# A change to a kernel

A Trainium2 kernel in raw Bass. Each change is traced through the code before it is run; then its result is given, and at the end why.

## The inputs

From the reference program:

~~~python
D_MODEL = 1024
BATCH = 1
SEQ = 2048
DEPTH = 1
DEC_BATCH = 8
DEC_SEQ = 8
PAST_LEN = 16384
PAGE_SIZE = 128
MIX_WIDTH = D_MODEL
POOL_WIDTH = MIX_WIDTH // 2
SSM_WIDTH = MIX_WIDTH - POOL_WIDTH
POOL_WINDOWS = (2, 4, 8, 16)
N_POOL_GROUPS = len(POOL_WINDOWS)
POOL_GROUP = POOL_WIDTH // N_POOL_GROUPS
POOL_BUF = max(POOL_WINDOWS) - 1
SSM_GROUP = 16
N_SSM_GROUPS = SSM_WIDTH // SSM_GROUP
SSM_STATE = 64
DT_MIN = 1e-3
DT_MAX = 1e-1
N_EXPERT_GROUPS = 4
EXPERTS_PER_GROUP = 4
N_EXPERTS = N_EXPERT_GROUPS * EXPERTS_PER_GROUP
EXPERT_TOP_K = 2
EXPERT_HIDDEN = 256
N_MOD = 6
EPS = 1e-6
kernel_name = 'hybrid_pool_s5_hmoe_adaln_step'
~~~

The reference program's inputs, by name, type and shape:

~~~text
x_prompt: float32 [1, 2048, 1024]
x_sample: float32 [8, 8, 1024]
c_prompt: float32 [1, 1024]
c_sample: float32 [8, 1024]
state_pool: float32 [1, 8, 15, 512]
state_ssm_re: float32 [1, 8, 32, 64]
state_ssm_im: float32 [1, 8, 32, 64]
w_ada: float32 [1, 1024, 6144]
b_ada: float32 [1, 6144]
norm1_g: float32 [1, 1024]
w_in: float32 [1, 1024, 1024]
pool_w: float32 [1, 4, 128, 128]
pool_scale: float32 [1, 512]
ssm_a_re: float32 [1, 32, 64]
ssm_a_im: float32 [1, 32, 64]
ssm_log_dt: float32 [1, 32]
ssm_b_re: float32 [1, 32, 64, 16]
ssm_b_im: float32 [1, 32, 64, 16]
ssm_c_re: float32 [1, 32, 16, 64]
ssm_c_im: float32 [1, 32, 16, 64]
ssm_d: float32 [1, 32, 16]
glu_w: float32 [1, 512, 512]
glu_b: float32 [1, 512]
w_out: float32 [1, 1024, 1024]
norm2_g: float32 [1, 1024]
router_w1: float32 [1, 1024, 4]
router_b1: float32 [1, 4]
router_w2: float32 [1, 4, 1024, 4]
router_b2: float32 [1, 4, 4]
exp_w_gate: float32 [1, 16, 1024, 256]
exp_w_up: float32 [1, 16, 1024, 256]
exp_w_down: float32 [1, 16, 256, 1024]
final_norm_g: float32 [1024]
~~~

## The kernel

This version passes the check below. Parts that the changes do not touch are left out, as marked.

~~~python
from contextlib import ExitStack
import numpy as np
import concourse.bass as bass
from concourse import mybir
F32 = mybir.dt.float32
F32R = mybir.dt.float32r
I32 = mybir.dt.int32
BF16 = mybir.dt.bfloat16
ALU = mybir.AluOpType
ACT = mybir.ActivationFunctionType
AX_X = mybir.AxisListType.X
P = 128
D = 1024
KD = D // P
HALF = D // 2
QH = HALF // P
TP = 2048
NSEQ = 8
# ... lines 19 to 22 left out
BLK = 512
NBLK = TP // BLK
TPB = BLK // P
STEP = 8
# ... lines 27 to 29 left out
G = 32
GH = 16
NS = 64
PAIRS = G // 2
# ... lines 34 to 41 left out
CR = 32
MAXT = (2 * TOK + NE * (P - 1)) // P // 2 * 2
class Chain:
    def __init__(self, eng, sem):
        self.eng, self.sem, self.base, self.n = eng, sem, 0, 0
    def link(self, ins):
        self.n += 1
        ins.then_inc(self.sem, 1)
        self.eng.wait_ge(self.sem, self.base + self.n)
class Core:
# ... lines 52 to 56 left out
    def sb(self, stack, name, shape, dt=F32):
        size = 2 if dt == BF16 else 4
        for n in shape[1:]:
            size *= n
        at, full = self.top, f"{self.stage}_{name}"
        self.top = at + (size + 31) // 32 * 32
        assert self.top <= SBUF_BYTES, (full, self.top)
        stack.callback(self.release, at)
        self.where[name] = at
        return self.nc.alloc_sbuf_tensor_at(full, shape, dt, offset=at)
    def over(self, name, shape, base, dt=F32, skip=0):
        return self.nc.alloc_sbuf_tensor_at(f"{self.stage}_{name}", shape, dt, offset=self.where[base] + skip)
# ... lines 69 to 104 left out
CP = 2
NCK = PAIRS // CP
CHUNKS_PER_BLOCK = NCK // NBLK
ADA2_W = D
ADA2_N = 4 * D // ADA2_W
CW = ADA2_W // 4
def front(k, a, T, u_pool, u_ssm, mod_d, mix_d, vb_d, cl_d, kk_d):
# ... lines 112 to 114 left out
    with ExitStack() as st:
        cT = k.sb(st, "cT", [P, KD, CR])
        w_hi = k.sb(st, "w_hi", [P, KD, D], F32R)
        w_lo = k.sb(st, "w_lo", [P, KD, D], F32R)
# ... lines 119 to 121 left out
        raw1 = [k.over(f"raw1_{i}", [P, 2 * D], ("hT_hi", "hT_hi", "hT_lo", "hT_lo")[i], skip=i % 2 * (HP // 2))
                for i in range(4)]
        wraw = [k.over(f"wraw_{h}", [P, KD, BLK], ("hT_hi", "hT_lo")[h], skip=HP) for h in range(2)]
        xraw = k.sb(st, "xraw", [P, TPB, D])
        hf = k.sb(st, "hf", [P, 2, BLK])
        c_sb = k.over("c_sb", [ROWS, D], "hf")
        ust = k.sb(st, "ust", [P, 2, BLK])
# ... lines 129 to 135 stand in the diff
        CL = k.sb(st, "CLst", [P, 2, CP, (STEP + 1) * GH])
        zu = k.sb(st, "zu", [P, 2, BUF + BLK])
        zw = k.sb(st, "zw", [P, 2, BUF + BLK])
        b1 = k.over("b1", [P, BLK], "zw")
        pooled = k.sb(st, "pooled", [P, BLK])
        arow = k.over("arow", [PAIRS, 3, P], "pooled")
        dtrow = k.over("dtrow", [PAIRS, 4], "pooled", skip=3 * P * 4)
# ... lines 143 to 145 left out
        b2 = k.sb(st, "b2", [P, 2, CW])
        modA = k.sb(st, "modA", [P, BLK])
# ... lines 148 to 155 stand in the diff
        n1col = k.sb(st, "n1col", [P, KD])
        pscale = k.sb(st, "pscale", [P, QH])
# ... lines 158 to 164 left out
        psX = k.ps(st, "psX", [P, 2, BLK])
        psC = k.ps(st, "psC", [P, BLK])
        names = ("c_in", "tab_in", "c3_in", "b3_in", "d3_in", "pw_in", "small_in", "b2_in0", "b2_in1",
# ... lines 168 to 174 stand in the diff
        raw2_in = [k.sem(f"fr_raw2_in{i}") for i in range(2)]
        w_in = [k.sem(f"fr_w_in{i}") for i in range(2)]
        ust_out = [k.sem(f"fr_ust_out{i}") for i in range(2)]
        tst_out = [k.sem(f"fr_tst_out{i}") for i in range(2)]
        x_s = a["x_sample"].rearrange("b t d -> (b t) d")
        NA = KD
# ... lines 181 to 187 stand in the diff
            return FILL0 + 2 * c + 1
        def t_steps(m):
            return (2 * (m - 3), 2 * (m - 3) + 1) if 3 <= m <= 6 else ()
        with nc.Block() as block:
            @block.sync
            def _(sp):
# ... lines 194 to 196 left out
                sp.dma_start(c_sb[1:ROWS, :], a["c_sample"]).then_inc(s["c_in"], 16)
# ... lines 198 to 203 stand in the diff
                    sp.dma_start(raw1[t % 4][:], ada[t, :, 0:2 * D]).then_inc(raw1_in[t % 4], 16)
                for t in range(4):
                    ada_first(t)
                for c in range(4):
                    sp.dma_start(b1[CR * c:CR * c + CR, :], a["b_ada"][:, c * BLK:(c + 1) * BLK].broadcast_to([CR, BLK])
                                 ).then_inc(s["small_in"], 16)
                sp.dma_start(n1col[:], a["norm1_g"][0].rearrange("(k p) -> p k", p=P),
                             allow_slow_non_contiguous=True).then_inc(s["small_in"], 16)
                sp.dma_start(xraw[:], a["x_prompt"][0, 0:BLK, :].rearrange("(j p) d -> p j d", p=P)
# ... lines 213 to 230 stand in the diff
                    if n >= 2:
                        sp.wait_ge(s["ada2_mm"], n - 1)
                    sp.dma_start(raw2[:, n % 2, :], ada[t, :, c0:c0 + ADA2_W]).then_inc(raw2_in[n % 2], 16)
                def bias_second(j):
                    if j >= 2:
                        sp.wait_ge(s["a2_ev"], j - 1)
                    for c in range(4):
                        c0 = 2 * D + j * ADA2_W + c * CW
                        sp.dma_start(b2[CR * c:CR * c + CR, j % 2, :], a["b_ada"][:, c0:c0 + CW].broadcast_to([CR, CW])
                                     ).then_inc(s[f"b2_in{j % 2}"], 16)
                def mod_store(j):
                    sp.wait_ge(s["a2_ev"], j + 1)
                    for c in range(4):
                        c0 = 2 * D + j * ADA2_W + c * CW
                        sp.dma_start(mod_d[:, c0:c0 + CW], modrow[CR * c:CR * c + ROWS, j % 2, :]).then_inc(s[f"mod_out{j % 2}"], 16)
                def vb_store(c):
                    f = vb_fill(c)
                    sp.wait_ge(s["x_evac"], f + 1)
                    sp.dma_start(vb_d[:, :, c * CP:(c + 1) * CP, :],
                                 tst[:, f % 2, :].rearrange("p (i k n) -> p i k n", i=2, k=CP)).then_inc(tst_out[f % 2], 16)
# ... lines 251 to 258 stand in the diff
                def pool_store(b, q):
                    sp.wait_ge(s["p_evac"], 4 * b + q + 1)
                    sp.dma_start(mix_d[q * P:(q + 1) * P, b * BLK:(b + 1) * BLK], pst[:]).then_inc(s["p_out"], 16)
                def x_load(b):
# ... lines 263 to 266 left out
                    else:
# ... lines 268 to 274 stand in the diff
                for b in range(NBLK):
                    for m in range(KD):
                        sp.wait_ge(s["u_evac"], 8 * b + m + 1)
                        if m >= QH:
                            c0 = NSEQ + b * (BLK // STEP)
                            sp.dma_start(u_ssm[(m - QH) * P:(m - QH + 1) * P, :, c0:c0 + BLK // STEP],
# ... lines 281 to 302 left out
                sp.wait_ge(s["tail_ok"], 1 + QH * NBLK)
                sp.dma_start(u_pool[:, 0:BUF].rearrange("(q p) j -> p q j", p=P), tail[:]).then_inc(s["tail_out"], 16)
                mod_store(ADA2_N - 1)
                kk_store(NCK - 1)
# ... lines 307 to 315 left out
                sp.wait_ge(s["cl_out"], 16 * NCK)
# ... lines 317 to 323 stand in the diff
            def _(pool):
# ... lines 325 to 330 stand in the diff
                pool.iota(cnt_i[:], [[1, 16]], base=1, channel_multiplier=0).then_inc(s["cnt_i_ok"], 1)
                pool.memset(tail[:], 0.0).then_inc(s["tail_ok"], 1)
                pool.wait_ge(s["tail_ok"], 1)
                for b in range(NBLK):
                    for q, w in enumerate(WINDOWS):
# ... lines 336 to 339 left out
                        pool.tensor_copy(tail[:, q, :], u[:, BLK:BLK + BUF]).then_inc(s["tail_ok"], 1)
# ... lines 341 to 348 left out
                        if b == 0:
                            if q == 0:
                                pool.wait_ge(s["cnt_ok"], 1)
                            h = BUF + 16
                            pool.tensor_tensor(zc[:, BUF:h], zc[:, BUF:h], cnt[:, q, :], ALU.mult).then_inc(s["pool_step"], 1)
# ... lines 354 to 357 left out
                        pool.wait_ge(s["tail_ok"], n + 2)
# ... lines 359 to 361 left out
            def _(pe):
                idt = k.ident
# ... lines 364 to 380 left out
                def turn(b, t, rows, tiles):
# ... lines 382 to 385 left out
                    for j in range(tiles):
                        mm = pe.transpose(psT[:, t % 2, j * P:j * P + rows], xraw[0:rows, j, t * P:(t + 1) * P],
                                          idt[0:rows, 0:rows])
                    mm.then_inc(s["t_done"], 1)
                def product(b, m):
# ... lines 391 to 396 left out
                    for t in range(KD):
                        mm = matmul3(pe, psM[:, m % 2, :], w_hi[:, t, m * P:(m + 1) * P], w_lo[:, t, m * P:(m + 1) * P],
                                     hT_hi[:, b % 2, t, :], hT_lo[:, b % 2, t, :], t == 0, t == KD - 1)
                    mm.then_inc(s["mm_done"], 1)
                def fill(f):
                    if f >= 2:
                        pe.wait_ge(s["x_evac"], f - 1)
                    return psX[:, f % 2, :]
                def vb_turn(c):
                    x = fill(vb_fill(c))
                    pe.wait_ge(s["wb_ready"], c + 1)
                    for i in range(2):
                        for j in range(CP):
                            mm = pe.transpose(x[:, (i * CP + j) * P:(i * CP + j + 1) * P], WB[:, i, j, :], idt[:])
                    mm.then_inc(s["x_fill"], 1)
# ... lines 412 to 426 stand in the diff
                        pe.wait_ge(s["pw_in"], 32)
# ... lines 428 to 434 left out
                for t in range(KD):
                    mm = pe.transpose(psC[:, t * ROWS:(t + 1) * ROWS], cs[:, t * P:(t + 1) * P], idt[0:ROWS, 0:ROWS])
# ... lines 437 to 440 left out
                pe.wait_ge(s["dt_row"], 1)
# ... lines 442 to 447 stand in the diff
                    turn(0, t, P, TPB)
                pe.wait_ge(s["mod_sb"], 1)
                for q in range(4):
                    mm = pe.transpose(psC[:, q * P:(q + 1) * P], modA[:, q * P:(q + 1) * P], idt[:])
# ... lines 452 to 463 stand in the diff
                        ada_second(8 * b + m)
                        if m in VB_AT:
                            vb_turn(2 * b + VB_AT[m])
                        if m in POOL_AT:
                            pooled_product(b, POOL_AT[m])
                        if m in KK_AT:
                            kk_product(2 * b + KK_AT[m])
# ... lines 471 to 477 left out
                for n in range(2):
                    c = slice(n * BLK, (n + 1) * BLK)
                    for t in range(KD):
                        mm = matmul3(pe, psM[0:TS, n, :], hT_hi[:, NBLK % 2, t, 0:TS], hT_lo[:, NBLK % 2, t, 0:TS],
                                     w_hi[:, t, c], w_lo[:, t, c], t == 0, t == KD - 1)
# ... lines 483 to 489 left out
            def _(act):
                def norm(b, rows, tiles):
                    act.wait_ge(s["x_in"], 16 * b + 16)
                    for j in range(tiles):
                        if 4 * b + j:
                            act.wait_ge(s["sq"], 4 * b + j)
                        act.activation(junk[0:rows, :], xraw[0:rows, j, :], ACT.Square, accum_out=ss[0:rows, j:j + 1]
                                       ).then_inc(s["sq"], 1)
                    act.wait_ge(s["ms"], b + 1)
                    act.activation(ss[0:rows, 2 * TPB:2 * TPB + tiles], ss[0:rows, TPB:TPB + tiles],
# ... lines 500 to 506 left out
                def evac(b, m):
                    act.wait_ge(s["mm_done"], 8 * b + m + 1)
                    if m < QH:
                        if 4 * b + m >= 2:
                            act.wait_ge(s["pooled_ok"], 4 * b + m - 1)
                        act.copy(zu[:, m % 2, BUF:], psM[:, m % 2, :]).then_inc(s["u_evac"], 1)
                    else:
                        if 2 * b + (m - QH) // 2:
# ... lines 515 to 525 stand in the diff
                    if n:
                        act.wait_ge(s["p_out"], 16 * n)
                    else:
                        act.wait_ge(s["pw_in"], 32)
                    act.activation(pst[:], psC[:], ACT.Copy, scale=pscale[:, q:q + 1]).then_inc(s["p_evac"], 1)
                act.wait_ge(s["c_in"], 32)
# ... lines 532 to 537 stand in the diff
                norm(0, P, TPB)
                act.wait_ge(s["modt_sb"], 4)
                for t in range(KD):
                    modulate(0, t)
                for h in range(2):
                    act.wait_ge(w_in[h], 16)
# ... lines 544 to 552 stand in the diff
                        if m == 1:
                            if b + 1 < NBLK:
                                norm(b + 1, P, TPB)
# ... lines 556 to 570 stand in the diff
                act.wait_ge(ust_out[0], 16 * 2 * NBLK)
                act.copy(ust[:, 0, 0:QH * TS], psT[:, 0, 0:QH * TS]).then_inc(s["u_evac"], 1)
                act.wait_ge(ust_out[1], 16 * 2 * NBLK)
                act.copy(ust[:, 1, 0:QH * TS].rearrange("p (m s c) -> p m s c", m=QH, s=STEP),
# ... lines 575 to 577 left out
            def _(dve):
# ... lines 579 to 630 left out
                def more_powers():
                    m = 1
                    while m < STEP:
                        bc = [PW[:, i, m:m + 1, :].broadcast_to([P, m, PAIRS]) for i in range(2)]
# ... lines 635 to 647 left out
                    tt(S[14], S[14], S[15], ALU.add)
                    ch.link(tt(S[16], S[16], S[17], ALU.subtract))
# ... lines 650 to 662 stand in the diff
                        dve.wait_ge(s["x_fill"], vb_fill(c - 1) + 1)
                    n = CP * STEP * GH
                    t = [t4[:, j, 0:n].rearrange("p (k t h) -> p k t h", k=CP, h=GH) for j in range(4)]
                    pb = [PW[:, i, 0:STEP, ks].rearrange("p t k -> p k t").unsqueeze(3).broadcast_to([P, CP, STEP, GH])
                          for i in range(2)]
                    bb = [Bb[:, i, ks].unsqueeze(2).broadcast_to([P, CP, STEP, GH]) for i in range(2)]
                    wo = [WB[:, i].rearrange("p k (t h) -> p k t h", h=GH) for i in range(2)]
                    cmul(wo[0], wo[1], pb[0], pb[1], bb[0], bb[1], t)
                    dve.sem_inc(s["wb_ready"], 1)
                def cl_chunk(c):
                    ks = slice(c * CP, (c + 1) * CP)
                    if c:
# ... lines 675 to 681 stand in the diff
                    cb = [C[:, i, ks].unsqueeze(2).broadcast_to([P, CP, STEP + 1, GH]) for i in range(2)]
                    co = [CL[:, i].rearrange("p k (t h) -> p k t h", h=GH) for i in range(2)]
                    cmul(co[0], co[1], pb[0], pb[1], cb[0], cb[1], t, neg_i=True)
                    dve.sem_inc(s["cl_ready"], 1)
# ... lines 686 to 693 stand in the diff
                        dst = (ph[:, j, 0, :], ph[:, j, 1, :])
                        cmul(dst[0], dst[1], src[0], src[1], src[0], src[1], S[16:20])
                        unit(dst[0], dst[1], S[16], S[17])
                def normalise(b, rows, tiles):
                    dve.wait_ge(s["sq"], 4 * b + tiles)
                    ts(ss[0:rows, TPB:TPB + tiles], ss[0:rows, 0:tiles], 1.0 / D, EPS, ALU.mult, ALU.add
                       ).then_inc(s["ms"], 1)
                    dve.wait_ge(s["rt"], b + 1)
                    dve.reciprocal(ss[0:rows, 3 * TPB:3 * TPB + tiles],
                                   ss[0:rows, 2 * TPB:2 * TPB + tiles]).then_inc(s["rstd"], 1)
                    dve.wait_ge(s["rstd"], b + 1)
                    for j in range(tiles):
                        ins = ts(xraw[0:rows, j, :], xraw[0:rows, j, :], ss[0:rows, 3 * TPB + j:3 * TPB + j + 1], None,
                                 ALU.mult)
                    ins.then_inc(s["xn_done"], 1)
                def split(b, t, w):
                    dve.wait_ge(s["hf_done"], 8 * b + t + 1)
                    hi, lo = hT_hi[:, b % 2, t, 0:w], hT_lo[:, b % 2, t, 0:w]
                    dve.tensor_copy(hi, hf[:, t % 2, 0:w]).then_inc(s["hi_done"], 1)
# ... lines 713 to 718 stand in the diff
                        tt(w_lo[:, 2 * j:2 * j + 2, c], wraw[h][:, 2 * j:2 * j + 2, :],
                           w_hi[:, 2 * j:2 * j + 2, c].bitcast(F32), ALU.subtract).then_inc(s["w_l"], 1)
                def mod_row(j):
                    dve.wait_ge(s["ada2_mm"], KD * (j + 1))
                    dve.wait_ge(s[f"b2_in{j % 2}"], 64 * (j // 2 + 1))
                    if j >= 2:
                        dve.wait_ge(s[f"mod_out{j % 2}"], 64 * (j // 2))
# ... lines 726 to 732 stand in the diff
                exp(dtrow[:, 2:4], dtrow[:, 0:2], [sm[0:PAIRS, j, 0:2] for j in (20, 21, 22)],
                    sm[0:PAIRS, 23, 0:2].bitcast(I32))
                dve.tensor_copy(arow[:, 2, :].rearrange("k (g p) -> k g p", g=2),
                                dtrow[:, 2:4].unsqueeze(2).broadcast_to([PAIRS, 2, NS])).then_inc(s["dt_row"], 1)
                dve.wait_ge(s["cnt_i_ok"], 1)
                ch.link(dve.tensor_copy(cnt[:, QH, :], cnt_i[:]))
                for q, w in enumerate(WINDOWS):
                    ins = ts(cnt[:, q, :], cnt[:, QH, :], float(w), None, ALU.min)
                ch.link(ins)
                dve.reciprocal(cnt[:, 0:QH, :], cnt[:, 0:QH, :]).then_inc(s["cnt_ok"], 1)
                dve.wait_ge(s["x_evac"], 1)
# ... lines 744 to 749 left out
                mc = psC[:].rearrange("p (q c r) -> p c q r", c=4, r=CR)
                for c in range(2):
                    dve.tensor_copy(B1[:, 4 * c:4 * c + 4, :], mc[:, c, :, 0:ROWS]).then_inc(s["modt_sb"], 1)
                for c in range(2):
                    stt(out=A1[:, 4 * c:4 * c + 4, :], in0=mc[:, 2 + c, :, 0:ROWS], scalar=1.0,
                        in1=n1col[:, 4 * c:4 * c + 4].unsqueeze(2).broadcast_to([P, 4, ROWS]),
                        op0=ALU.add, op1=ALU.mult).then_inc(s["modt_sb"], 1)
# ... lines 757 to 763 stand in the diff
                for b in range(NBLK):
# ... lines 765 to 776 left out
                    for t in range(KD):
                        if b + 1 == NBLK:
# ... lines 779 to 781 left out
                            tt(h, ps, A1[:, t, 1:ROWS].unsqueeze(2).broadcast_to([P, NSEQ, LSEQ]), ALU.mult
                               ).then_inc(s["hs"], 1)
                            dve.wait_ge(s["hs"], t + 1)
                            tt(h, h, B1[:, t, 1:ROWS].unsqueeze(2).broadcast_to([P, NSEQ, LSEQ]), ALU.add
# ... lines 786 to 796 left out
def mixers(k, a, o, T_, u_pool, u_ssm, mix_d, g_d, vb_d, cl_d, kk_d):
# ... lines 798 to 800 left out
    with ExitStack() as st:
        U = k.sb(st, "U", [P, G, NCH])
        H = k.sb(st, "H", [P, 2, PAIRS, NCH + 1])
# ... lines 804 to 806 left out
        CL = k.sb(st, "CL", [P, 2, PAIRS, (STEP + 1) * GH])
# ... lines 808 to 825 left out
        psX = k.ps(st, "psX", [P, 4, BLK])
# ... lines 827 to 833 left out
        order = ["hist", "h0", "np_s", "np_p"] + [f"V{i}" for i in range(2 * PAIRS)] + \
            [f"Y{i}" for i in range(G)] + ["fin_p", "fin_s"]
        at = {n: i for i, n in enumerate(order)}
        with nc.Block() as block:
            @block.sync
            def _(sp):
                for i in range(STEP):
                    sp.dma_start(U[i * GH:(i + 1) * GH, :, :],
                                 u_ssm[:, STEP - 1 - i, :].rearrange("(g h) c -> h g c", h=GH)).then_inc(s["u_in"], 16)
# ... lines 843 to 854 left out
                sp.dma_start(pscale[:], a["pool_scale"][0].rearrange("(q p) -> p q", p=P),
                             allow_slow_non_contiguous=True).then_inc(s["pw_in"], 16)
                for i in range(2):
                    sp.dma_start(CL[:, i], cl_d[:, i]).then_inc(s["cl_in"], 16)
                sp.wait_ge(s["t_zero"], 1)
                for i in range(STEP):
                    t = STEP - 1 - i
                    sp.dma_start(T[i * GH:(i + 1) * GH, :, t * GH:P], kk_d[:, :, 0:P - t * GH]).then_inc(s["t_in"], 16)
# ... lines 863 to 865 left out
            def _(pool):
# ... lines 867 to 869 left out
                pool.wait_ge(s["x_evac"], at["hist"] + 1)
# ... lines 871 to 883 left out
            def _(pe):
                idt = k.ident
                def slot(n):
                    i = at[n]
                    if i >= 4:
                        pe.wait_ge(s["x_evac"], i - 3)
# ... lines 890 to 903 left out
                mm.then_inc(s["x_fill"], 1)
# ... lines 905 to 908 left out
                mm.then_inc(s["x_fill"], 1)
# ... lines 910 to 913 left out
                mm.then_inc(s["x_fill"], 1)
# ... lines 915 to 917 left out
                mm.then_inc(s["x_fill"], 1)
                pe.wait_ge(s["u_in"], 16 * STEP)
                pe.wait_ge(s["vb_in"], 32)
                for p in range(PAIRS):
                    for i in range(2):
# ... lines 923 to 926 left out
                        mm.then_inc(s["x_fill"], 1)
# ... lines 928 to 932 left out
                for g in range(G):
                    p, g2 = divmod(g, 2)
# ... lines 935 to 940 left out
                    mm.then_inc(s["x_fill"], 1)
# ... lines 942 to 944 left out
                mm.then_inc(s["x_fill"], 1)
# ... lines 946 to 949 left out
                mm.then_inc(s["x_fill"], 1)
            @block.scalar
            def _(act):
                def evac(n, out, rows=P, w=BLK, func=None, f=None):
                    i = at[n]
                    act.wait_ge(s["x_fill"], i + 1)
# ... lines 956 to 958 left out
                    (act.activation(out, x, func) if func else act.copy(out, x)).then_inc(s["x_evac"], 1)
# ... lines 960 to 964 left out
                act.wait_ge(s["x_evac"], at["np_p"] + 1)
                act.dma_start(o["pool_s"][0, :, BUF - LSEQ:BUF, :], nprow[:, 0, :]).then_inc(s["np_out"], 16)
                act.dma_start(o["pool_p"][0, 0], nprow[0:BUF, 1, :]).then_inc(s["np_out"], 16)
                for p in range(PAIRS):
                    for i in range(2):
                        n = at[f"V{2 * p + i}"]
                        act.wait_ge(s["x_fill"], n + 1)
                        act.copy(vs[:, i, p, :], psX[:, n % 4, 0:NSEQ])
                        act.copy(H[:, i, p, NSEQ + 1:NCH + 1], psX[:, n % 4, NSEQ:NCH]).then_inc(s["x_evac"], 1)
# ... lines 974 to 982 left out
                for g in range(G):
# ... lines 984 to 986 left out
                    act.wait_ge(s["x_evac"], at[f"Y{g}"] + 1)
# ... lines 988 to 991 left out
                act.wait_ge(s["x_evac"], at["fin_s"] + 1)
# ... lines 993 to 998 left out
                for u in range(2):
                    act.wait_ge(y_out[u], 16 * (G // 2))
                    act.wait_ge(p_out[u], 32)
            @block.vector
            def _(dve):
# ... lines 1004 to 1022 left out
                dve.wait_ge(s["x_evac"], at["h0"] + 1)
                for i in range(2):
                    dve.tensor_copy(H[:, i, :, 0:NSEQ].rearrange("p k b -> p b k"), h0[:, i])
                    ins = dve.memset(H[:, i, :, NSEQ:NSEQ + 1], 0.0)
                ins.then_inc(s["h_head"], 1)
                n0, PER = ch.n, 8
                with dve.Fori(0, PAIRS - 1, 2) as p0:
                    ch.base, ch.n = p0 * (PER // 2) + n0, 0
                    dve.wait_ge(s["x_evac"], p0 * 2 + (at["V3"] + 1))
# ... lines 1032 to 1059 left out
                for i in range(2):
                    ins = tt(fin_s[:, i], fin_t[:, i], vs[:, i].rearrange("p k b -> p b k"), ALU.add)
                ins.then_inc(s["fin_ok"], 1)
def glu(k, a, g_d, mix_d, wo_hi, wo_lo):
    nc = k.nc
    k.stage = "glu"
    CB = BLK // STEP
    with ExitStack() as st:
# ... lines 1068 to 1085 left out
        with nc.Block() as block:
            def g_load(sp, b, u, w):
                c0 = b * CB + NSEQ if w == BLK else 0
                for q in range(QH):
                    sp.dma_start(gf[:, u, q, 0:w].rearrange("p (s c) -> p s c", s=STEP),
                                 g_d[q * P:(q + 1) * P, :, bass.ds(c0, w // STEP)]).then_inc(g_in[u], 16)
            @block.sync
            def _(sp):
# ... lines 1094 to 1096 left out
                sp.dma_start(gb[:], a["glu_b"][0].rearrange("(q p) -> p q", p=P),
                             allow_slow_non_contiguous=True).then_inc(gb_in, 16)
# ... lines 1099 to 1118 left out
            def _(act):
                act.wait_ge(gw_in, 16)
                act.copy(gw_hi[:], gw[:]).then_inc(gw_h, 1)
                def split_hi(b):
# ... lines 1123 to 1126 left out
                    act.copy(g_hi[:, u, :, 0:w], gf[:, b % 3, :, 0:w]).then_inc(ghi, 1)
                split_hi(0)
                act.wait_ge(gb_in, 16)
                for b in range(NBLK + 1):
                    u, w = b % 2, BLK if b < NBLK else TS
                    for m in range(QH):
                        if m == 1 and b < NBLK:
                            split_hi(b + 1)
                        if m == 3 and b < WP:
                            act.wait_ge(wraw_in[b % 2], 16 * (b // 2 + 1))
                            act.copy(wo_hi[:, :, b * BLK // 2:(b + 1) * BLK // 2], wraw[:, b % 2]).then_inc(wo_h, 1)
# ... lines 1138 to 1189 left out
def out_projection(k, a, mod_d, mix_d, acc_d, x2s_d, h2_d, wo_hi, wo_lo, lg):
# ... lines 1191 to 1193 left out
    with ExitStack() as st:
# ... lines 1195 to 1221 left out
        LAST = NT - 1
        mixv = mix_d.rearrange("(k p) n -> p k n", p=P)
        x_s = a["x_sample"].rearrange("b t d -> (b t) d")
        with nc.Block() as block:
            @block.sync
            def _(sp):
                def load_mix(t, u):
                    c0 = t * P if isinstance(t, int) else sp.snap(t * P)
                    sp.dma_start(mixf[:, u], mixv[:, :, bass.ds(c0, P)]).then_inc(m_in[u], 16)
                def load_x(t, u):
                    c0 = t * P if isinstance(t, int) else sp.snap(t * P)
                    sp.dma_start(xt[:, u, :], a["x_prompt"][0, bass.ds(c0, P), :]).then_inc(xt_in[u], 16)
                def store(t, u, rows):
                    c0 = t * P if isinstance(t, int) else sp.snap(t * P)
                    sp.wait_ge(h2_done, t + 1)
                    x2 = x2s_d[:, :] if rows == TS else acc_d[bass.ds(c0, rows), :]
                    sp.dma_start(x2, xt[0:rows, u, :]).then_inc(xt_out[u], 16)
                    sp.dma_start(h2_d[bass.ds(c0, rows), :], h2[0:rows, u, :]).then_inc(h2_out[u], 16)
                for u in range(2):
                    load_mix(u, u)
                for i, (dst, c0) in enumerate(((g1, 2 * D), (sh2, 3 * D), (a2, 4 * D))):
                    sp.dma_start(dst[:, 0, :], mod_d[0:1, c0:c0 + D].broadcast_to([P, D])).then_inc(rows_in, 16)
                    sp.dma_start(dst[0:TS, 1, :], mod_d[1:ROWS, c0:c0 + D].unsqueeze(1)
                                 .broadcast_to([NSEQ, LSEQ, D])).then_inc(rows_in, 16)
                sp.dma_start(n2[:], a["norm2_g"].broadcast_to([P, D])).then_inc(rows_in, 16)
# ... lines 1247 to 1250 left out
                sp.dma_start(rb[:, 0:4], a["router_b1"].broadcast_to([P, 4])).then_inc(rw_in, 16)
# ... lines 1252 to 1280 left out
            def _(act):
                def split_hi(t, u):
# ... lines 1283 to 1285 left out
                    act.copy(m_hi[:, u], mixf[:, u]).then_inc(mhi, 1)
                def norm(t, u, rows):
                    act.wait_ge(x2_done, t + 1)
                    act.activation(junk[0:rows, :], xt[0:rows, u, :], ACT.Square,
                                   accum_out=ss[0:rows, u, 0:1]).then_inc(sq, 1)
                    act.wait_ge(ms, t + 1)
                    act.activation(ss[0:rows, u, 2:3], ss[0:rows, u, 1:2], ACT.Sqrt).then_inc(rt, 1)
# ... lines 1293 to 1421 left out
        self.w_lo = k.sb(st, "we_lo", [P, 2, KD, 2 * FH], F32R)
# ... lines 1423 to 1449 left out
def routing(k, a, h2_d, lg, R, W):
    nc = k.nc
    k.stage = "routing"
    with ExitStack() as st:
        sb = lambda n, s, d=F32: k.sb(st, n, s, d)
# ... lines 1455 to 1501 left out
        with nc.Block() as block:
# ... lines 1503 to 1518 left out
            def _(act):
# ... lines 1520 to 1524 left out
                for h in range(4):
                    act.copy(W.w_hi[:, 0, 2 * h:2 * h + 2, :], W.wraw[:, 0, 2 * h:2 * h + 2, :]).then_inc(W.whi, 1)
                act.wait_ge(W.draw_in[0], 16)
                act.copy(W.d_hi[:, 0], W.draw[:, 0]).then_inc(W.dhi, 1)
# ... lines 1529 to 1657 left out
def experts(k, a, h2_d, acc_d, mod_d, R, W):
    nc = k.nc
    k.stage = "experts"
    with ExitStack() as st:
        wraw, draw, w_hi, w_lo, d_hi, d_lo = W.wraw, W.draw, W.w_hi, W.w_lo, W.d_hi, W.d_lo
# ... lines 1663 to 1671 left out
        g2 = k.sb(st, "g2", [P, D])
# ... lines 1673 to 1675 left out
        psX = k.ps(st, "psX", [P, D])
# ... lines 1677 to 1691 left out
        with nc.Block() as block:
            @block.sync
            def _(sp):
                sp.dma_start(g2[:], mod_d[0:1, 5 * D:6 * D].broadcast_to([P, D])).then_inc(g2_in, 16)
# ... lines 1696 to 1731 left out
            def _(act):
                last = last_tile(act)
                def split_gu(e, parts):
                    u = slice(e % 2, e % 2 + 1) if isinstance(e, int) else bass.ds(act.snap(e & 1), 1)
                    act.wait_ge(raw_ok, e + 1)
                    for h in parts:
                        q = slice(h * 2, h * 2 + 2)
                        act.copy(w_hi[:, u, q, :], wraw[:, u, q, :]).then_inc(whi, 1)
                def split_d(e):
                    u = slice(e % 2, e % 2 + 1) if isinstance(e, int) else bass.ds(act.snap(e & 1), 1)
                    act.wait_ge(draw_ok, e + 1)
                    act.copy(d_hi[:, u], draw[:, u]).then_inc(dhi, 1)
                def x_hi_of(t, u):
                    act.wait_ge(xt_ps, t + 1)
                    act.copy(x_hi[:, u], psX[:].rearrange("p (k n) -> p k n", k=KD)).then_inc(xhi, 1)
# ... lines 1747 to 1751 left out
                def hidden_hi(t):
# ... lines 1753 to 1755 left out
                    act.copy(t_hi[:], psH[:].rearrange("p (k n) -> p k n", k=FQ)).then_inc(hthi, 1)
# ... lines 1757 to 1902 left out
def final_norm(k, a, o, acc_d, x2s_d, mod_d):
    nc = k.nc
    k.stage = "final_norm"
    LAST = NT - 1
    with ExitStack() as st:
# ... lines 1908 to 1910 left out
        g2 = k.sb(st, "g2", [TS, D])
# ... lines 1912 to 1918 left out
        with nc.Block() as block:
            @block.sync
            def _(sp):
# ... lines 1922 to 1925 left out
                for t in range(LAST):
                    sp.dma_start(x3[:, t, :], acc_d[t * P:(t + 1) * P, :]).then_inc(x_in[t], 16)
                    if t == 0:
                        sp.dma_start(gn[:], a["final_norm_g"].unsqueeze(0).broadcast_to([P, D])).then_inc(rows_in, 16)
# ... lines 1930 to 1938 left out
            def _(act):
                for i, t in enumerate(ORDER):
                    rows = P if t < LAST else TS
# ... lines 1942 to 1948 left out
                    act.activation(ss[0:rows, t, 2:3], ss[0:rows, t, 1:2], ACT.Sqrt).then_inc(rt, 1)
            @block.vector
            def _(dve):
# ... lines 1952 to 1954 left out
                dve.tensor_tensor(xs, xs, g2[:], ALU.mult).then_inc(gated, 1)
# ... lines 1956 to 1970 left out
        self.to = k.sb(st, "to", [P, NCOL], I32)
# ... lines 1972 to 1975 left out
def hybrid_step(nc, a, o):
    with ExitStack() as s0:
        k = Core(nc, s0)
        k.ident = k.sb(s0, "ident", [P, P])
# ... lines 1980 to 1989 left out
        kk_d = k.dram("kk_d", [GH, G, P])
# ... lines 1991 to 2003 left out
        with ExitStack() as st:
            k.stage = "weights"
            W = ExpertWeights(k, st)
# ... lines 2007 to 2023 left out
~~~

## The check

Each version is built for the chip and then run in the instruction-level simulator with its race detector on. The run must end, and the outputs must be finite and agree with the reference within bounds. A version can fail by a data race, a semaphore race, a deadlock, NaN or inf, wrong values, a read of memory that it has not written, or a refusal by the build. The simulator fills memory that was never written with NaN and refuses most reads of bytes that still belong to an earlier tile. The race detector takes semaphore waits and drains, with what follows from them, as order. Queue order serves between TensorE's matmuls and transposes, except in the row-tile case below; on another engine it does not order a compute instruction's write after an earlier compute instruction's read, whatever the distance. It also counts as data races, when nothing orders them, two engines on one PSUM bank and 32-partition quadrant, reads included; two matmuls from different row tiles of one tiling mode into one bank and quadrant; and two Pool instructions in which different Q7 cores both read or both write the same 16 partitions, the cores being counted from each operand's start partition. A wait on an engine's compute instruction covers its earlier compute instructions. Most reads of SBUF or PSUM bytes last written under another tensor's name are refused, padding included.

## Change 1, to the kernel above

~~~diff
--- before.py
+++ after.py
@@ -129,7 +129,8 @@
         cs = k.over("cs", [ROWS, D], "ust")
         raw2 = k.sb(st, "raw2", [P, 2, ADA2_W])
         u_s = k.over("u_s", [TS, 2, HALF], "raw2")
-        crow = k.over("crow", [GH, 2, G * NS], "raw2")
+        crow = k.over("crow", [GH, 2, G * NS], "w_lo")
+        brow = k.over("brow", [PAIRS, 2, 2 * GH * NS], "w_lo", skip=2 * G * NS * 4)
         t4 = k.sb(st, "t4", [P, 4, CP * (STEP + 1) * GH])
         WB = k.sb(st, "WB", [P, 2, CP, P])
         tst = k.sb(st, "tst", [P, 2, BLK])
@@ -148,8 +149,9 @@
         B = k.sb(st, "B", [P, 2, PAIRS, GH])
         Bb = k.sb(st, "Bb", [P, 2, PAIRS, GH])
         C = k.sb(st, "C", [P, 2, PAIRS, GH])
-        dd = k.sb(st, "dd", [GH, G, GH])
-        dskip = k.sb(st, "dskip", [GH, G])
+        dd = k.sb(st, "dd", [P, NCK, GH])
+        diag = k.sb(st, "diag", [P, 2, GH])
+        dskip = k.sb(st, "dskip", [P, NCK])
         ss = k.sb(st, "ss", [P, 4 * TPB])
         A1 = k.sb(st, "A1", [P, KD, ROWS])
         B1 = k.sb(st, "B1", [P, KD, ROWS])
@@ -168,7 +170,7 @@
                  "ident_ok", "ct_zero", "silu_done", "ct_ps", "ct_sb", "dt_row", "arg", "sins", "ada_mm", "mod_sb",
                  "modt_ps", "modt_sb", "w_h", "w_l", "x_in", "sq", "ms", "rt", "rstd", "xn_done", "t_done", "hf_done",
                  "hi_done", "lo_done", "hs", "mm_done", "u_evac", "us_done", "ada2_mm", "a2_ev", "mod_out0", "mod_out1", "wb_ready",
-                 "cl_ready", "cl_out", "x_fill", "x_evac", "kk_half", "kk_add", "cnt_i_ok", "cnt_ok", "tail_ok", "pool_step",
+                 "cl_ready", "cl_out", "x_fill", "x_evac", "kk_add", "cnt_i_ok", "cnt_ok", "tail_ok", "pool_step",
                  "pooled_ok", "p_mm", "p_evac", "p_out", "tail_out", "dve_step")
         s = {n: k.sem("fr_" + n) for n in names}
         raw1_in = [k.sem(f"fr_raw1_in{i}") for i in range(4)]
@@ -181,7 +183,7 @@
         VB_AT = {1: 0, 5: 1}
         KK_AT = {4: 0, 7: 1}
         POOL_AT = {2: 0, 3: 1, 4: 2, 6: 3}
-        FILL0 = 2
+        FILL0 = 3
         def vb_fill(c):
             return FILL0 + 2 * c
         def kk_fill(c):
@@ -198,6 +200,11 @@
                 for i, n in enumerate(("ssm_a_re", "ssm_a_im")):
                     sp.dma_start(arow[:, i, :], a[n][0].rearrange("(k g) p -> k (g p)", g=2)).then_inc(s["tab_in"], 16)
                 sp.dma_start(dtrow[:, 0:2], a["ssm_log_dt"][0].rearrange("(k g) -> k g", g=2)).then_inc(s["tab_in"], 16)
+                for i, n in enumerate(("ssm_c_re", "ssm_c_im")):
+                    sp.dma_start(crow[:, i, :].rearrange("h (g p) -> h g p", g=G),
+                                 a[n][0].rearrange("g h p -> h g p")).then_inc(s["c3_in"], 16)
+                for i, n in enumerate(("ssm_b_re", "ssm_b_im")):
+                    sp.dma_start(brow[:, i, :], a[n][0].rearrange("(k g) p h -> k (g p h)", g=2)).then_inc(s["b3_in"], 16)
                 def ada_first(t):
                     if t >= 4:
                         sp.wait_ge(s["ada_mm"], t - 3)
@@ -213,18 +220,15 @@
                              ).then_inc(s["x_in"], 16)
                 for t in range(4, NA):
                     ada_first(t)
-                for i, n in enumerate(("ssm_c_re", "ssm_c_im")):
-                    sp.dma_start(crow[:, i, :].rearrange("h (g p) -> h g p", g=G),
-                                 a[n][0].rearrange("g h p -> h g p")).then_inc(s["c3_in"], 16)
                 for h in range(2):
                     sp.dma_start(wraw[h][:], w[:, :, h * BLK:(h + 1) * BLK]).then_inc(w_in[h], 16)
-                for i, n in enumerate(("ssm_b_re", "ssm_b_im")):
-                    sp.dma_start(B[:, i], a[n][0].rearrange("(k g) p h -> (g p) k h", g=2)).then_inc(s["b3_in"], 16)
                 sp.dma_start(pw[:], a["pool_w"][0].rearrange("q c d -> c q d")).then_inc(s["pw_in"], 16)
                 sp.dma_start(pscale[:], a["pool_scale"][0].rearrange("(q p) -> p q", p=P),
                              allow_slow_non_contiguous=True).then_inc(s["pw_in"], 16)
-                sp.dma_start(dskip[:], a["ssm_d"][0].rearrange("g h -> h g"),
-                             allow_slow_non_contiguous=True).then_inc(s["d3_in"], 16)
+                sp.wait_ge(s["ct_zero"], 2)
+                for i in range(4):
+                    sp.dma_start(dskip[CR * i:CR * i + GH, :], a["ssm_d"][0].rearrange("(n c) h -> c h n", c=4)[i],
+                                 allow_slow_non_contiguous=True).then_inc(s["d3_in"], 16)
                 def ada_second(n):
                     j, t = divmod(n, KD)
                     c0 = 2 * D + j * ADA2_W
@@ -251,8 +255,8 @@
                 def kk_store(c):
                     f = kk_fill(c)
                     sp.wait_ge(s["kk_add"], c + 1)
-                    sp.dma_start(kk_d[:, 2 * CP * c:2 * CP * (c + 1), :],
-                                 tst[0:GH, f % 2, :].rearrange("h (g n) -> h g n", n=P)).then_inc(tst_out[f % 2], 16)
+                    for i in range(4):
+                        sp.dma_start(kk_d[:, 4 * c + i, :], tst[CR * i:CR * i + GH, f % 2, 0:P]).then_inc(tst_out[f % 2], 16)
                 def cl_store(c):
                     sp.wait_ge(s["cl_ready"], c + 1)
                     sp.dma_start(cl_d[:, :, c * CP:(c + 1) * CP, :], CL[:]).then_inc(s["cl_out"], 16)
@@ -268,7 +272,6 @@
                         sp.dma_start(xraw[0:TS, 0, :], x_s).then_inc(s["x_in"], 16)
                 for j in range(2):
                     bias_second(j)
-                sp.wait_ge(s["x_fill"], 2)
                 for n in range(2):
                     ada_second(n)
                 x_load(1)
@@ -317,7 +320,7 @@
                 for u in range(2):
                     sp.wait_ge(s[f"mod_out{u}"], 64 * (ADA2_N // 2))
                 for u in range(2):
-                    sp.wait_ge(tst_out[u], 16 * NCK)
+                    sp.wait_ge(tst_out[u], (64, 16)[u] * NCK)
                 sp.wait_ge(ust_out[0], 16 * (2 * NBLK + 1))
                 sp.wait_ge(ust_out[1], 16 * (2 * NBLK + QH))
             @block.gpsimd
@@ -325,6 +328,7 @@
                 ch = Chain(pool, s["pool_step"])
                 pool.memset(k.ident[:], 0.0).then_inc(s["ident_ok"], 1)
                 pool.memset(cT[:], 0.0).then_inc(s["ct_zero"], 1)
+                pool.memset(dskip[:], 0.0).then_inc(s["ct_zero"], 1)
                 pool.wait_ge(s["ident_ok"], 1)
                 pool.affine_select(out=k.ident[:], in_=k.ident[:], compare_op=ALU.not_equal, fill=1.0, base=0,
                                    pattern=[[-1, P]], channel_multiplier=1).then_inc(s["ident_ok"], 1)
@@ -412,15 +416,13 @@
                 def kk_product(c):
                     x = fill(kk_fill(c))
                     pe.wait_ge(s["cl_ready"], c + 1)
-                    for g2 in range(2):
-                        r = slice(NS * g2, NS * g2 + NS)
-                        if g2:
-                            pe.wait_ge(s["kk_half"], c + 1)
+                    for i in range(2):
                         for j in range(CP):
-                            for i in range(2):
-                                mm = pe.matmul(x[0:GH, (2 * j + g2) * P:(2 * j + g2 + 1) * P], Bb[r, i, c * CP + j, :],
-                                               CL[r, i, j, 0:P], start=i == 0, stop=i == 1)
-                        mm.then_inc(s["x_fill"] if g2 else s["kk_half"], 1)
+                            for g2 in range(2):
+                                r, o0 = slice(NS * g2, NS * g2 + NS), CR * (2 * j + g2)
+                                mm = pe.matmul(x[o0:o0 + GH, 0:P], Bb[r, i, c * CP + j, :], CL[r, i, j, 0:P],
+                                               start=i == 0, stop=i == 1)
+                    mm.then_inc(s["x_fill"], 1)
                 def pooled_product(b, q):
                     n = 4 * b + q
                     if n == 0:
@@ -442,6 +444,21 @@
                 for i in range(3):
                     mm = pe.transpose(psX[:, 0, i * PAIRS:(i + 1) * PAIRS], arow[:, i, :], idt[0:PAIRS, 0:PAIRS])
                 mm.then_inc(s["x_fill"], 1)
+                pe.wait_ge(s["c3_in"], 32)
+                x = fill(1)
+                for i in range(2):
+                    for p in range(PAIRS):
+                        c0 = (i * PAIRS + p) * GH
+                        mm = pe.transpose(x[:, c0:c0 + GH], crow[:, i, p * P:(p + 1) * P], idt[0:GH, 0:GH])
+                mm.then_inc(s["x_fill"], 1)
+                pe.wait_ge(s["b3_in"], 32)
+                x = fill(2)
+                for i in range(2):
+                    for h in range(GH):
+                        c0 = (i * GH + h) * PAIRS
+                        mm = pe.transpose(x[:, c0:c0 + PAIRS], brow[:, i, :].rearrange("k (q h) -> k h q", h=GH)[:, h],
+                                          idt[0:PAIRS, 0:PAIRS])
+                mm.then_inc(s["x_fill"], 1)
                 for t in range(2, NA):
                     ada_first(t)
                 for t in range(2):
@@ -452,12 +469,6 @@
                 mm.then_inc(s["modt_ps"], 1)
                 for t in range(2, KD):
                     turn(0, t, P, TPB)
-                pe.wait_ge(s["c3_in"], 32)
-                for i in range(2):
-                    for p in range(PAIRS):
-                        c0 = (i * PAIRS + p) * GH
-                        mm = pe.transpose(psX[:, 1, c0:c0 + GH], crow[:, i, p * P:(p + 1) * P], idt[0:GH, 0:GH])
-                mm.then_inc(s["x_fill"], 1)
                 for b in range(NBLK):
                     for m in range(KD):
                         product(b, m)
@@ -515,11 +526,11 @@
                             act.wait_ge(ust_out[m % 2], 16 * (2 * b + (m - QH) // 2))
                         act.copy(ust[:, m % 2, :].rearrange("p (s c) -> p c s", s=STEP),
                                  psM[:, m % 2, :].rearrange("p (c s) -> p c s", s=STEP)).then_inc(s["u_evac"], 1)
-                def table(f, rows):
+                def table(f, w, parts):
                     act.wait_ge(s["x_fill"], f + 1)
                     if f >= FILL0 + 2:
-                        act.wait_ge(tst_out[f % 2], 16 * ((f - FILL0) // 2))
-                    act.copy(tst[0:rows, f % 2, :], psX[0:rows, f % 2, :]).then_inc(s["x_evac"], 1)
+                        act.wait_ge(tst_out[f % 2], 16 * parts * ((f - FILL0) // 2))
+                    act.copy(tst[:, f % 2, 0:w], psX[:, f % 2, 0:w]).then_inc(s["x_evac"], 1)
                 def pooled_out(b, q):
                     n = 4 * b + q
                     act.wait_ge(s["p_mm"], n + 1)
@@ -532,6 +543,13 @@
                 act.activation(cs[:], c_sb[:], ACT.Silu).then_inc(s["silu_done"], 1)
                 act.wait_ge(s["x_fill"], 1)
                 act.copy(sm[:, 0:3, :].rearrange("p a k -> p (a k)"), psX[:, 0, 0:3 * PAIRS]).then_inc(s["x_evac"], 1)
+                act.wait_ge(s["x_fill"], 2)
+                act.copy(C[:].rearrange("p a k h -> p (a k h)"), psX[:, 1, :]).then_inc(s["x_evac"], 1)
+                act.wait_ge(s["x_fill"], 3)
+                for i in range(2):
+                    ins = act.copy(B[:, i].rearrange("p k h -> p h k"),
+                                   psX[:, 0, i * GH * PAIRS:(i + 1) * GH * PAIRS].rearrange("p (h k) -> p h k", h=GH))
+                ins.then_inc(s["x_evac"], 1)
                 act.wait_ge(s["arg"], 1)
                 act.activation(sm[:, 9, :], sm[:, 7, :], ACT.Sin)
                 act.activation(sm[:, 10, :], sm[:, 8, :], ACT.Sin).then_inc(s["sins"], 1)
@@ -544,9 +562,6 @@
                     for j in range(4):
                         act.copy(w_hi[:, 2 * j:2 * j + 2, h * BLK:(h + 1) * BLK], wraw[h][:, 2 * j:2 * j + 2, :]
                                  ).then_inc(s["w_h"], 1)
-                    if h == 0:
-                        act.wait_ge(s["x_fill"], 2)
-                        act.copy(C[:].rearrange("p a k h -> p (a k h)"), psX[:, 1, :]).then_inc(s["x_evac"], 1)
                 for b in range(NBLK):
                     for m in range(KD):
                         evac(b, m)
@@ -556,15 +571,15 @@
                             else:
                                 norm(NBLK, TS, 1)
                         if m - 1 in VB_AT:
-                            table(vb_fill(2 * b + VB_AT[m - 1]), P)
+                            table(vb_fill(2 * b + VB_AT[m - 1]), BLK, 1)
                         if m - 1 in POOL_AT:
                             pooled_out(b, POOL_AT[m - 1])
                         if m - 1 in KK_AT:
-                            table(kk_fill(2 * b + KK_AT[m - 1]), GH)
+                            table(kk_fill(2 * b + KK_AT[m - 1]), P, 4)
                         if b + 1 < NBLK:
                             for t in t_steps(m):
                                 modulate(b + 1, t)
-                    table(kk_fill(2 * b + 1), GH)
+                    table(kk_fill(2 * b + 1), P, 4)
                 act.wait_ge(s["mm_done"], 8 * NBLK + 1)
                 act.copy(u_s[:, 0, :], psM[0:TS, 0, :]).then_inc(s["us_done"], 1)
                 act.wait_ge(s["mm_done"], 8 * NBLK + 2)
@@ -650,13 +665,16 @@
                     tt(S[14], S[14], S[13], ALU.mult)
                     ch.link(tt(S[15], S[16], S[13], ALU.mult))
                 def input_rows():
-                    dve.wait_ge(s["b3_in"], 32)
+                    dve.wait_ge(s["x_evac"], 3)
                     kb = [S[14 + i].unsqueeze(2).broadcast_to([P, PAIRS, GH]) for i in range(2)]
                     t = [t4[:, j, 0:PAIRS * GH].rearrange("p (k h) -> p k h", k=PAIRS) for j in range(4)]
                     cmul(Bb[:, 0], Bb[:, 1], B[:, 0], B[:, 1], kb[0], kb[1], t)
-                    dve.wait_ge(s["d3_in"], 16)
-                    ch.link(tt(dd[:], dskip[:].unsqueeze(2).broadcast_to([GH, G, GH]),
-                               k.ident[0:GH, 0:GH].unsqueeze(1).broadcast_to([GH, G, GH]), ALU.mult))
+                    tt(diag[:, 0, :], k.ident[:, 0:GH], k.ident[:, CR:CR + GH], ALU.add)
+                    ch.link(tt(diag[:, 1, :], k.ident[:, 2 * CR:2 * CR + GH], k.ident[:, 3 * CR:3 * CR + GH], ALU.add))
+                    ch.link(tt(diag[:, 0, :], diag[:, 0, :], diag[:, 1, :], ALU.add))
+                    dve.wait_ge(s["d3_in"], 64)
+                    ch.link(tt(dd[:], dskip[:].unsqueeze(2).broadcast_to([P, NCK, GH]),
+                               diag[:, 0, :].unsqueeze(1).broadcast_to([P, NCK, GH]), ALU.mult))
                 def vb_chunk(c):
                     ks = slice(c * CP, (c + 1) * CP)
                     if c:
@@ -675,7 +693,7 @@
                         dve.wait_ge(s["x_fill"], kk_fill(c - 1) + 1)
                         dve.wait_ge(s["cl_out"], 16 * c)
                     else:
-                        dve.wait_ge(s["x_evac"], 2)
+                        dve.wait_ge(s["x_evac"], 3)
                     t = [t4[:, j, :].rearrange("p (k t h) -> p k t h", k=CP, h=GH) for j in range(4)]
                     pb = [PW[:, i, :, ks].rearrange("p t k -> p k t").unsqueeze(3).broadcast_to([P, CP, STEP + 1, GH])
                           for i in range(2)]
@@ -686,8 +704,8 @@
                 def kk_diag(c):
                     f = kk_fill(c)
                     dve.wait_ge(s["x_evac"], f + 1)
-                    x = tst[0:GH, f % 2, :].rearrange("h (g n) -> h g n", n=P)[:, :, 0:GH]
-                    tt(x, x, dd[:, 2 * CP * c:2 * CP * (c + 1), :], ALU.add).then_inc(s["kk_add"], 1)
+                    x = tst[:, f % 2, 0:GH]
+                    tt(x, x, dd[:, c, :], ALU.add).then_inc(s["kk_add"], 1)
                 def phases(j0, j1):
                     for j in range(j0, j1):
                         src = (ph[:, j - 1, 0, :], ph[:, j - 1, 1, :]) if j else (S[10], S[9])
@@ -713,6 +731,8 @@
                     dve.wait_ge(s["hi_done"], 8 * b + t + 1)
                     tt(lo, hf[:, t % 2, 0:w], hi.bitcast(F32), ALU.subtract).then_inc(s["lo_done"], 1)
                 def weights_lo(h):
+                    if h == 0:
+                        dve.wait_ge(s["x_fill"], 3)
                     for j in range(4):
                         dve.wait_ge(s["w_h"], 4 * h + j + 1)
                         c = slice(h * BLK, (h + 1) * BLK)
@@ -726,7 +746,7 @@
                     tt(modrow[:, j % 2, :], psA[:, 0:CW], b2[:, j % 2, :], ALU.add
                        ).then_inc(s["a2_ev"], 1)
                 dve.wait_ge(s["ct_ps"], 1)
-                dve.wait_ge(s["ct_zero"], 1)
+                dve.wait_ge(s["ct_zero"], 2)
                 dve.tensor_copy(cT[:, :, 0:ROWS], psC[:, 0:KD * ROWS].rearrange("p (k r) -> p k r", r=ROWS)
                                 ).then_inc(s["ct_sb"], 1)
                 dve.wait_ge(s["tab_in"], 48)
@@ -757,7 +777,6 @@
                 for t in range(KD):
                     split(0, t, BLK)
                 weights_lo(0)
-                dve.wait_ge(s["x_fill"], 2)
                 more_powers()
                 weights_lo(1)
                 input_rows()
~~~

### Trace

1. Hunks in order.
   - `crow` moves from `raw2` to `w_lo`; new `brow` lies on `w_lo` at skip 16384.
   - `dd`, `dskip` become P-row tables; `diag` is new.
   - `kk_half` is dropped.
   - `FILL0` goes from 2 to 3.
   - SP: `crow`/`brow` loads go early, the old loads go; `dskip` comes by four DMAs behind `ct_zero` 2.
   - `kk_store`: four DMAs on `tst_out[0]`; the SP wait `x_fill` 2 goes; final wait `(64, 16)[u] * NCK`.
   - Pool: a memset of `dskip`.
   - PE: `kk_product` uses four column tiles; fills 1 and 2 follow fill 0.
   - Act: `table` takes width and parts; C and B are evacuated early.
   - DVE: `input_rows`, `cl_chunk`, `kk_diag`, `weights_lo` and the `ct_zero` wait change.

2. Sizes of the overlays. `crow` is 2·32·64·4 = 16384 B per partition; `brow` is 2·(2·16·64)·4 = 16384 B at skip 2·2048·4 = 16384. `w_lo` is 8·1024·4 = 32768 B, so both fit exactly. `dd` falls from 2048 B to 8·16·4 = 512 B, `dskip` from 128 to 32, and `diag` adds 128. Space shrinks.

3. Who writes `w_lo` while `crow`/`brow` live? The printed writer is `weights_lo`, on DVE. It now has `dve.wait_ge(s["x_fill"], 3)` for h == 0. Increment 3 sits on the last `brow` transpose, and a wait covers the earlier `crow` transposes. Each half of `w_lo` is then written whole under its own name before `matmul3` reads it. Any other overlay on `w_lo` would be in left-out lines.

4. `raw2` without the SP wait. The wait protected `crow` there. `crow` has gone, and `u_s` is written only after the block loop. `ada_second(0)` and `(1)` write fresh bytes. Closed. The removed `dve.wait_ge(s["x_fill"], 2)` before `more_powers()` is covered by the wait for 3 in `weights_lo(0)`, which runs first.

5. Fill numbering.
   - Fill 0 is the `arow` transposes, bank 0. Fill 1 is `crow`, bank 1. Fill 2 is `brow`, bank 0, after `x_evac` ≥ 1.
   - `vb_fill(c)` = 3+2c, bank 1; `kk_fill(c)` = 4+2c, bank 0.
   - PE order in block 0: m=1 fill 3, m=4 fill 4, m=5 fill 5, m=7 fill 6. Act empties in that order one m later, the last after the loop.
   - Fill 3 waits `x_evac` 2 (C gone from bank 1); fill 4 waits 3 (B gone from bank 0). Last: `kk_fill(7)` = 18 waits 17.
   No bank is written while Act reads it.

6. Could the early fills deadlock? PE waits `c3_in` 32 and `b3_in` 32; those DMAs leave SP before `ada_first(0)` and have no printed wait. Fill 2 needs `x_evac` 1, which Act gives after `c_in` and `x_fill` 1. Act then waits for `x_fill` 2 and 3 before Sin, and PE reaches both without `sins`. DVE needs `x_evac` 1 for its tables. No cycle.

7. Layouts of B and C. `brow` row k holds (g p h); the view `k (q h) -> k h q` at h gives 128 elements with step 16, and its transpose puts (g p) on partitions and k on columns at (i·16+h)·16. Act reads `p (h k)` and writes `p k h -> p h k`, so B[p,i,k,h] is what the old DMA gave. 2·16·16 = 512 columns fill one bank. The increment is on the second copy; a wait on it covers the first. C keeps its old column formula. `input_rows` and `cl_chunk` wait `x_evac` 3.

8. `kk_product` tiles. Output partitions are 32·(2j+g2): j=0 gives 0 and 32, j=1 gives 64 and 96, width 16. Contraction rows are 0–63 for g2=0 and 64–127 for g2=1. Do two row tiles meet in a bank and quadrant? Quadrants 0 and 2 receive only the lower row tile, 1 and 3 only the upper. The PSUM page of the Trainium skill keeps the collision per bank and quadrant, so dropping `kk_half` is sound. Starts 0/32/64/96 are legal column tiles by its TensorE page.

9. Accumulation with i outermost: four groups are open together in one bank. A start clears its bank only on the quadrants its output touches, per the PSUM page. Each quadrant sees start at i=0 and an add at i=1 from the same row tile. The sum is intact. The increment on the last matmul covers the earlier ones.

10. `table(kk_fill, P, 4)` reads all 128 partitions, though matmuls write only 16 of each 32. Are partitions 16–31 unwritten? Fill 2 wrote all 128 partitions and all 512 columns of bank 0 under `psX`; a start clears bits, not data. The rest is finite old data, later added to zeros and never stored.

11. `tst` and its semaphores. kk fills are even: slot 0, 4·16 = 64 per chunk; vb fills are odd: slot 1, 16 per chunk. `table` at f = 4+2c waits 64·((2c+1)//2) = 64c; at f = 3+2c it waits 16c. For c=0 both skip (4 < 5). For c=7 the kk wait is 448, with exactly seven stores issued, because store 7 needs `kk_add` 8, later than that table. The final waits are 512 and 128. No partial count satisfies a wait.

12. `dskip` and `dd`. Pool zeroes all 128 rows and raises `ct_zero` to 2; SP waits for 2 before writing the rows. Both increments come from Pool in order, and DVE's wait moves to 2, so cT is covered. `(n c) h -> c h n` at i gives [16, 8] for dskip[32i:32i+16, :]. DVE waits `d3_in` 64. `diag` sums four identity column blocks, giving 1 where p % 32 = h < 16; `ch.link` stands after the second and third adds, so each read follows its write. All operands start at partition 0.

13. Does the group order match? Chunk c, tile i = 2j+g2 is pair 2c+j, half g2, group 4c+2j+g2 = 4c+i. `kk_store` writes `kk_d[:, 4 * c + i, :]` and `dd[:, c, :]` holds ssm_d of group 4n+i with n=c. `kk_diag` adds columns 0–15 after `x_evac` f+1, and the store waits `kk_add`. Consistent.

14. Overwrite of `CL`: `cl_chunk(c)` still waits `x_fill` at `kk_fill(c-1)+1` and `cl_out`; the increment follows all eight matmuls. Ordered.

15. No fault was found. The riskiest access is the `crow`/`brow` overlay on `w_lo`, closed by `dve.wait_ge(s["x_fill"], 3)`; next is the loss of `kk_half`, closed by the distinct quadrants in `o0 = CR * (2 * j + g2)`. What remains is chiefly left-out lines that might use `w_lo` early. The forecast is a pass.

Verdict before the run: it passes the check (chance of passing: 86 in 100).

### Result

The version passed the check. It also gave the right result on a Trainium2 chip.

## Why change 1 passed

A near version failed with a data race:

~~~text
RaceCondition: Single-core race (core 0)
WRITE(front_raw1_0_58) without proper synchronization with prior op WRITE(front_brow_72) that updates fr_b3_in to 16, but this WRITE only waited on fr_b3_in >= 0. Both are SDMA packets (numbered per (queue, engine) ring, over the whole run, in the order their producers registered them): prior is packets on HWDGE queue of SP (qSPDynamicHW) engines 0,1,2,3,4,5,6,7,8,9,10,11,12,13,14,15 (#7 on engine 0); current is packets on HWDGE queue of SP (qSPDynamicHW) engines 0,1,2,3,4,5,6,7,8,9,10,11,12,13,14,15 (#9 on engine 0): the two DMAs spray these bytes over their engines differently (or the simula [cut]
[cut]
~~~

From that version to this one:

~~~diff
--- before.py
+++ after.py
@@ -131,5 +131,5 @@
         u_s = k.over("u_s", [TS, 2, HALF], "raw2")
         crow = k.over("crow", [GH, 2, G * NS], "w_lo")
-        brow = k.over("brow", [PAIRS, 2, 2 * GH * NS], "w_lo", skip=16 * P * GH)
+        brow = k.over("brow", [PAIRS, 2, 2 * GH * NS], "w_lo", skip=2 * G * NS * 4)
         t4 = k.sb(st, "t4", [P, 4, CP * (STEP + 1) * GH])
         WB = k.sb(st, "WB", [P, 2, CP, P])
~~~

The easiest place to break was the placement of `brow`, loaded by SP just before `ada_first(t)` sends `raw1` with no wait for t < 4. `w_lo` holds 8·1024·4 = 32768 bytes per partition, and `crow` takes the first 2·2048·4 = 16384. `skip=2 * G * NS * 4` is 16384, so `brow` fills bytes 16384 to 32768 and ends where `w_lo` ends.

The near version had `skip=16 * P * GH`, which is 32768: `brow` then began at the first byte past `w_lo`. The message names the pair, the write of `front_raw1_0` against the earlier write of `front_brow`, waiting only on `fr_b3_in >= 0`. `raw1_0` lies on `hT_hi` at skip 0, so `hT_hi` likely follows `w_lo`; its declaration is left out. Both are DMAs on SP's queue. The rule is in the message and in the Trainium skill's DMA page: one queue does not order two DMA writes; a wait on the first one's completion semaphore does.

Inside `w_lo`, the printed later writer is `weights_lo`, and `dve.wait_ge(s["x_fill"], 3)` holds it until the transposes of `crow` and `brow` are done. The dropped `kk_half` is safe because `o0 = CR * (2 * j + g2)` gives each quadrant a single row tile.

The trace in hindsight. Steps 2 and 3 decided it: 16384 plus 16384 bytes fill the 32768 of `w_lo` exactly, and `x_fill` 3 guards the overwrite. Step 2 is the very sum that the near version got wrong.

Step 3 left open an overlay on `w_lo` in left-out lines; the pass shows no race there in this run. Steps 6 and 11 rest partly on left-out lines, for waits not printed and for where `kk_store` is called; the clean end of the run settles both. Step 8's quadrant argument is supported by the run in the simulator and by the right result on the chip.

To carry over. When a staging buffer is laid over another tile at a byte skip, check that skip plus size stays within the host tile, since the bytes beyond may be a target of DMAs that leave the same queue with no wait. Then find the wait that holds the host's own first writer until the staged data has been read.
